# A change to a kernel

A Trainium2 kernel in raw Bass. Each change is traced through the code before it is run; then its result is given, and at the end why.

## The inputs

From the reference program:

~~~python
D_MODEL = 1024
BATCH = 1
SEQ = 512
DEPTH = 2
GRID_W = 64
CTX_LEN = 256
HEAD_DIM = 64
D_CONV = 512
CONV_K = 31
NA_HEADS = 8
NA_MAX_ROWS = 8
NA_COLS = 16
WA_HEADS = 8
WA_KV_HEADS = 2
WA_WINDOW = 128
WA_BLOCK = 128
ROPE_BASE = 10000.0
EPS = 1e-6
D_NA = NA_HEADS * HEAD_DIM
D_WA = WA_HEADS * HEAD_DIM
D_WA_KV = WA_KV_HEADS * HEAD_DIM
SPLIT_SIZES = (2 * D_CONV, D_CONV, D_NA, D_NA, D_NA, D_NA, D_WA, D_WA_KV, D_WA_KV, D_WA, 3 * D_MODEL)
D_IN = sum(SPLIT_SIZES)
SPLIT_POINTS = tuple(int(v) for v in np.cumsum(SPLIT_SIZES)[:-1])
SPLIT_STARTS = (0,) + SPLIT_POINTS
N_MIXERS = 2
LRU_WIDTH = 1280
LRU_BLOCKS = 10
LRU_BLOCK_W = LRU_WIDTH // LRU_BLOCKS
LRU_CONV = 4
LRU_C = 8.0
N_HEADS = 16
N_KV = 4
GROUP = N_HEADS // N_KV
N_BRANCH = 3
CMP_BLOCK = 32
CMP_STRIDE = 16
CMP_HIDDEN = 256
SEL_BLOCK = 64
N_SELECT = 8
WINDOW = 512
Q_BLOCK = 64
FORCED_BONUS = 1e4
NEG = -1e30
Q_COLS = N_HEADS * HEAD_DIM
KV_COLS = 2 * N_KV * HEAD_DIM
D_FF = 3072
FFN_CONV = 3
def setup_inputs(seed=0):
    out = dict(first_inputs(seed))
    for name, value in second_inputs(seed + 1).items():
        if name != "x":
            out[name + "_2"] = value
    return out
def setup_inputs(seed=0):
    import zlib
    import numpy as np
    out = dict(_drawn_inputs(seed))
    spreads = {}
    factors = {'norm_g': 8.0,
     'b_ada': 3.615,
     'conv_b': 8.0,
     'cln_g': 8.0,
     'cln_b': 8.0,
     'na_q_norm': 8.0,
     'na_k_norm': 8.0,
     'na_rpb': 8.0,
     'wa_q_norm': 8.0,
     'wa_k_norm': 8.0,
     'wa_sink': 8.0,
     'lru_gate_b_2': 180.096,
     'nsa_cmp_b1_2': 64.0,
     'ffn_conv_b_2': 30.648,
     'lru_norm_g_2': 64.0,
     'lru_conv_b_2': 64.0,
     'lru_gate_w_2': 47.424,
     'lru_a_param_2': 62.04,
     'nsa_norm_g_2': 8.0,
     'nsa_w_in_2': 3.337,
     'nsa_cmp_pos_2': 8.0,
     'nsa_cmp_w1_2': 5.437,
     'nsa_cmp_w2_2': 4.496,
     'nsa_w_out_2': 3.132,
     'ffn_norm_g_2': 8.0,
     'lru_w_in_2': 8.0,
     'lru_conv_w_2': 8.0,
     'lru_w_out_2': 8.0}
    for name, (base, spread) in spreads.items():
        noise = np.random.default_rng([zlib.crc32(name.encode()), seed]).standard_normal(out[name].shape)
        drawn = base * np.exp(spread * noise) if base else spread * noise
        out[name] = jnp.asarray(drawn.astype(out[name].dtype))
    for name, factor in factors.items():
        out[name] = (out[name] * factor).astype(out[name].dtype)
    return out
~~~

## The kernel

This version passes the check below. Parts that the changes do not touch are left out, as marked.

~~~python
import itertools
import math
from contextlib import ExitStack
import numpy as np
import concourse.bass as bass
from concourse import mybir
F32 = mybir.dt.float32
F32R = mybir.dt.float32r
ALU = mybir.AluOpType
ACT = mybir.ActivationFunctionType
AX = mybir.AxisListType
S = 512
# ... lines 13 to 36 left out
def listed(keys):
    out = []
    for k in keys:
        if isinstance(k, list):
            out += listed(k)
        elif k is not None:
            out.append(k)
    return out
class Events:
# ... lines 46 to 49 left out
        self.count, self.latest, self.at, self.seen = {}, {}, {}, {}
# ... lines 51 to 57 left out
    def did(self, name, *keys, by=1):
        n = self.count[name] = self.count.get(name, 0) + by
        self.latest[name.split("_")[0]] = (name, n)
        for k in keys:
            self.at.setdefault(k, []).append((name, n))
        return self.sem(name), by
    def here(self, who, key):
        if who in self.latest:
            self.at.setdefault(key, []).append(self.latest[who])
    def due(self, who, *keys):
        need, seen = {}, self.seen.setdefault(who, {})
        for k in listed(keys):
            for name, n in (self.known[k] if self.known is not None else ()):
                if n > seen.get(name, 0):
                    need[name] = seen[name] = n
        return [(self.sem(name), n) for name, n in sorted(need.items())]
class Ring:
# ... lines 75 to 77 left out
        self.slot, self.after = {}, {}
# ... lines 79 to 81 left out
    def release(self, name, *keys):
        i = self.slot[name]
        assert i not in self.idle
        self.idle.append(i)
# ... lines 86 to 98 left out
        self.banks, self.free, self.held, self.after = banks, free, {}, {}
    def take(self, name, which):
        self.held[name] = which
        self.after[name] = listed([self.free[i] for i in which])
# ... lines 103 to 159 left out
class Plan:
    def __init__(self, PS, STAT, T, U):
# ... lines 162 to 167 left out
        for L in range(2):
            self.mix(L)
# ... lines 170 to 178 left out
    def chunk(self, name, part, args):
        self.wj[name, part] = len(self.W)
        self.W.append(args)
# ... lines 182 to 188 left out
    def square(self, sq, k):
        self.tmp.take(("sqt", sq, k))
        self.tmp.release(("sqt", sq, k), ("sqm", sq, k))
# ... lines 192 to 234 left out
    def mix(self, L):
# ... lines 236 to 258 left out
            if (L, m) == (1, 1):
                self.mod_end(3)
            self.tmp.take(("csg", L, m))
            self.pairs.release(("cb", L, m), ("csg", L, m))
            self.win(("ca", L, m), L, 128 * m)
            self.pairs.release(("ca", L, m), ("glu", L, m))
            self.tmp.release(("csg", L, m), ("glu", L, m))
    def branch(self, L, br):
        cq, ck, cv, cg = (3584, 4096, 4224, 4352) if br else (1536, 2048, 2560, 3072)
        cm = 4864 + 1024 * (1 + br)
        nt, nst = (6 if L == 0 else 4), len(score_parts(L, br))
        def lin(kind, m, col):
            return [("lin", (kind, L, br, m), k, f"w_in{L}", (col + 128 * m) // 128, 8) for k in range(8)]
        def chain(kind, m):
            nm = (kind, L, br, m)
            if kind == "av":
                return {8: [("vev", nm)], 10: [("vt", nm)], 12: [("vout", nm)]} if br else {8: [("vev", nm)]}
            if kind == "ag":
                return {8: [("gev", nm)]}
            if kind == "mg":
                return {8: [("mgev", nm)]}
            c = {8: [("nrm1", nm)], 11: [("nrm2", nm)], 13 if br else 14: [("nrm3", nm)]}
            if br:
                c[15] = [("rot", nm)]
                c[16] = [("rot2", nm)]
            return c
        def tops(p, f):
            return [("max", L, br, p, f, j) for j in range(len(maxima(L, br)))]
        def rows(p, f):
            return [("tr", L, br, p, f, half) for half in range(2 if L == 0 else 1)]
        def used(p, f, among, after, pin):
            out = []
            for i in range(nst + 1):
                if i < nst:
                    out.append(("st", L, br, p, f, i))
                if i == 1 and br:
                    out.append(("es", L, br, p, f))
                if i:
                    out.append(("pv", L, br, p, f, i - 1))
                if i == after and among:
                    out.append(pin)
                if i >= after:
                    out += among[i - after:i - after + 1]
            return out + among[nst + 1 - after:] + ([("sink", L, br, p, f)] if br else []) + [("fin", L, br, p, f)]
        def heads(p):
            if p < 0:
                return []
            a, b = [None] * HOLDS[L][0], [None] * HOLDS[L][1]
            start = [5] + tops(0, 0) + a + rows(0, 0) + b if p == 0 else [2 if br else 4]
            ready = 19 if br else 23
            later = tops(p + 1, 0) if p < 3 else []
            return start + used(p, 0, tops(p, 1), 1, 0) + a + rows(p, 1) + b + used(p, 1, later, 3, ready) + (a + rows(p + 1, 0) + b[1:] if later else [])
        def woven(steps, at, first, last, extra):
            units = sum(isinstance(u, tuple) for u in extra)
            hold = sum(u is None for u in extra)
            held = min(1.0, 0.6 * (last - first) / max(hold, 1))
            when, t, n = {}, first, len(steps)
            for i, u in enumerate(extra):
                if u is None:
                    t, hold = t + held, hold - 1
                elif isinstance(u, int):
                    t = max(t, u)
                else:
                    t, units = t + max(0.0, last - t - held * hold) / units, units - 1
                    when.setdefault(min(n, int(t + 0.5)), []).append(u)
            out = []
            for i in range(n):
                out += [steps[i]] + at.pop(i + 1, []) + when.pop(i + 1, [])
            assert not when
            return out, {k - n: v for k, v in at.items()}
        def tapped(units, every, late=False):
            out, n = [], -every if late else 0
            for u in units:
                out.append(u)
                if u[0] == "lin" and not br:
                    n += 1
                    if n > 0 and int(n / every) > int((n - 1) / every) and taps:
                        out.append(taps.pop())
            return out
        taps = [("taps", L)] * (TAPS[L][0] - 2 * (3 - L) * TAPS[L][1])
# ... lines 339 to 353 stand in the diff
                    at.setdefault(len(steps) + k, []).extend(v)
                steps += lin(kind, m, col)
            n = len(steps)
# ... lines 357 to 364 stand in the diff
                    at.setdefault(n, []).extend(to)
                elif to and (ph > 1 or f == 0):
                    at.setdefault(1 if f else 18 if br else 23, []).extend(to)
            made, late = woven(steps, at, 0, n, heads(ph - 1))
            order += tapped(made, 3 if L == 0 else 5, ph > 0) + ([("gate", L, br, ph - 1, f) for f in range(2)] if ph else [])
        assert not late
        order += [("split", ("ag", L, br, m)) for m in range(4)]
        spots = iter(range(-2, 30))
        def beside(steps):
            out = list(steps)
            if L == 0 and not br and (i := next(spots)) >= 0:
                out += tick(i)
            return out
        def tick(i):
            return ([("modend", L, i // 8 - 2)] if i % 8 == 1 and i > 8 else []) + [("tick", i // 8 - 1, i % 8)]
        def merge(m):
            return lin("mg", m, cm) + [("mgev", ("mg", L, br, m))]
        def proj(m):
            nm = ("pj", L, br, m)
            return [("lin", nm, k, f"w_proj_{'c' if br else 'b'}{L}", m, 4) for k in range(4)] + [("pjev", nm)]
        if br:
            order += merge(4)
            for m in range(8):
# ... lines 388 to 394 stand in the diff
        conv = [[("ln1", L)], [("lnv", L)], [("ln2", L)], [("ln3", L), ("ln4", L, 0), ("ln4", L, 1), ("ln4", L, 2)]]
        for m in range(4):
            steps = lin("cg", m, 1024)
            order += beside(steps[0:2] + conv[m] + steps[2:] + [("cgev", ("cg", L, br, m))])
        order += [("ln4", L, 3)]
        for m in range(9):
            if m < 8:
                order += beside(lin("cm", m, 4864) + [("mgev", ("cm", L, br, m))])
            if m:
                nm = ("pa", L, br, m - 1)
                order += beside([("lin", nm, k, f"w_proj_a{L}", m - 1, 4) for k in range(4)] + [("paev", nm)])
        return order + (tick(30) + tick(31) + [("modend", L, 2)] if L == 0 else [])
    def attn(self, L, br):
        order = self.orders[L, br] = self.branch(L, br)
        for i in (2, 3):
            assert i in self.pairs.idle
        lent = self.pairs.lend([2, 3])
        p2, p3 = lent.slots
        B = self.banks[L, br] = Banks([p2[:, 0:512], p2[:, 512:1024], p3[:, 0:512], p3[:, 512:1024]],
                                      [lent.free[0], lent.free[0], lent.free[1], lent.free[1]])
        pt = self.pts[L, br] = Ring([0, 1])
        turn, tmp, pairs = 0, self.tmp, self.pairs
        for u in order:
            kind, nm = u[0], u[1]
            if kind == "lin":
                if u[2] == 0:
                    woven = nm[0] in ("ak", "aq", "av", "ag") or nm[0] == "mg" and nm[3] < 3 + br
                    self.linear(nm, [((u[3], u[4], 0, 128 * u[5], POOLED if woven and L and br else 1), list(range(u[5])))])
            elif kind == "nrm1":
                tmp.take((nm, "q"))
                tmp.take((nm, "s"))
                pairs.release(nm, (nm, "q"), (nm, "sq"))
            elif kind == "nrm2":
                pairs.take((nm, "p2"))
                tmp.take((nm, "y"))
            elif kind == "nrm3":
                pairs.release((nm, "p2"), (nm, "read"))
                tmp.release((nm, "y"), (nm, "y"))
                if not br:
                    tmp.release((nm, "s"), (nm, "y"))
            elif kind == "rot":
                pairs.take((nm, "p3"))
            elif kind == "rot2":
                pairs.release((nm, "p3"), (nm, "b"))
                tmp.release((nm, "s"), (nm, "y2"))
            elif kind == "out":
                if u[2] == 1:
                    tmp.release((nm, "q"), (nm, "out", 0), (nm, "out", 1))
            elif kind == "vev":
                tmp.take((nm, "v"))
                pairs.release(nm, (nm, "v"))
            elif kind == "vt":
                pairs.take((nm, "t"))
                tmp.release((nm, "v"), (nm, "t"))
            elif kind == "vout":
                pairs.release((nm, "t"), (nm, "out"))
            elif kind in ("gev", "mgev"):
                tmp.take((nm, "g"))
                pairs.release(nm, (nm, "g"))
            elif kind == "pjev":
                pairs.release(nm, ("yp",) + nm[1:] if br else ("y", L, 0, nm[3]))
                tmp.release((("mg",) + nm[1:], "g"), ("y", L, 2 * br, nm[3]))
            elif kind == "paev":
                pairs.release(nm, ("yc",) + nm[1:])
                tmp.release((("cm",) + nm[1:], "g"), ("y", L, 1, nm[3]))
            elif kind == "cgev":
                pairs.release(nm, ("cgs", L, nm[3]))
            elif kind == "tick":
                self.tick(*u[1:])
            elif kind == "modend":
                self.mod_end(u[2])
            elif kind == "split" and nm[3] == 0:
                pairs.give_back([2, 3], [listed(B.free[0:2]), listed(B.free[2:4])])
            elif kind == "ln1":
                pairs.take(("mean", L))
                pairs.release(("mean", L), ("cen", L))
                for m in range(4):
                    tmp.take(("csq", L, m))
                    tmp.release(("csq", L, m), ("csm", L, m))
            elif kind == "lnv":
# ... lines 475 to 500 left out
            elif kind == "gate":
                if u[4] == 1:
                    tmp.release((("ag", L, br, u[3]), "g"), ("gated", L, br, u[3], 0), ("gated", L, br, u[3], 1))
# ... lines 504 to 581 left out
    def unit(self, *u):
        self.norder.append(u)
# ... lines 584 to 598 left out
        elif u[0] in ("vt", "gt"):
            bank.take((u[1], "t"))
            tmp.release((u[1], "v"), (u[1], "t"))
        elif u[0] == "vout":
# ... lines 603 to 665 left out
    def nsa_projections(self):
        at = {(2, 4): [("const",)], (5, 3): [("gt", ("n", 20))], (5, 5): [("gl", 0)], (5, 7): [("gl", 1)], (6, 1): [("gl", 2)], (6, 3): [("gl", 3)],
              (12, 4): [("hid", 0)], (13, 0): [("c2", 0)], (13, 4): [("c2out", 0)], (16, 2): [("hid", 1)], (16, 6): [("c2", 1)], (17, 0): [("c2out", 1)]}
        for kv, i in ((0, 9), (1, 12)):
            for j in range(4):
                at.setdefault((i, 1 + 2 * j), []).append(("rr", kv, j))
        for kv, where in enumerate((((10, 2), (10, 6), (11, 2), (11, 6)), ((13, 2), (14, 2), (15, 2), (15, 6)))):
            for i, w in enumerate(where):
                at.setdefault(w, []).append(("w1", kv, i // 2, i % 2))
        for qt in range(4):
            for hf in range(2):
                at.setdefault((17 + qt, 2 + hf), []).extend([("c1", qt, hf), ("cadd", qt, hf)])
            at.setdefault((17 + qt, 4), []).append(("cexp", qt))
            at.setdefault((18 + qt, 1), []).append(("ct", qt))
            at.setdefault((18 + qt, 2), []).append(("cpt", qt))
        turns = [0, 1, 12, 16, 20, 2, 3, 8, 9, 4, 10, 11, 5, 13, 17, 6, 7, 14, 15, 18, 19]
        for i, m in enumerate(turns):
            if m in VALUES:
                at.setdefault((i + 1, 3), []).append(("vt", ("n", m)))
                at.setdefault((i + 1, 5), []).append(("vout", ("n", m)))
# ... lines 686 to 707 left out
    def nsa_scores(self):
        parts = [(g, qt, b, kt) for g in range(4) for qt in range(4) for b in range(2) for kt in range(qt + 1)]
        share, n = 0.0, len(parts)
        for i in range(n + 2):
# ... lines 712 to 727 left out
            if i % 2:
                for g, qt, b, kt in parts[max(i - 3, 0):i - 1]:
                    self.unit("pv", g, qt, b, kt)
                    if b == 0 and kt == 0:
                        self.unit("cv", g, qt)
                    if b == 1 and kt == qt:
                        self.unit("ev", g, qt)
def build(nc, t, out):
# ... lines 736 to 738 left out
    with ctx:
# ... lines 740 to 765 left out
        for L in range(2):
# ... lines 767 to 807 left out
        SM = sb("SM", [128, SM_N - SM_1])
# ... lines 809 to 855 left out
        did, due, here = E.did, E.due, E.here
# ... lines 857 to 948 left out
        def pe_square(pe, sq, k):
            ps, b = pairs.of(("sq", sq)), buf(("sqt", sq, k))
            for a0, n, c in RANGES[sq]:
                for w in due("pe", ("sqx", sq, k), pairs.after["sq", sq], ("co",)):
                    pe.wait_ge(*w)
                pe.matmul(ps[:, c:c + n], ones, b[:, a0:a0 + n], start=(k == 0), stop=(k == 7)).then_inc(*did("pe_sq", ("sqm", sq, k)))
# ... lines 955 to 1342 left out
        def moved(br, kind, dst, src, n):
            if br:
                return [(dst[:, 0:n], src[:, 0:n])]
            if kind == "aq":
# ... lines 1347 to 1350 left out
        def ranges_of(L, kind):
            return R768 if kind in ("ak", "av") else RX[L]
        def tokens(L, kind):
            return NT if kind in ("ak", "av") else NTK[L]
# ... lines 1355 to 1364 left out
        def queries_by(L, br, p, f):
            return [(("aq", L, br, p), "out", f), (("ak", L, br, 0), "out", p // 2) if br else (("ak", L, br, p), "out", f), ("kone", L, br)]
        def pe_step(pe, L, u):
# ... lines 1368 to 1370 left out
            if nm[0] == "pj":
                br, m = nm[2], nm[3]
                xh, xl, need = AGH[L, br][:, k, :], AGL[L, br][:, k, :], (("ag", L, br, k), "lo")
# ... lines 1374 to 1384 left out
        def pe_attn(pe, L, br):
            here("pe", ("attn", L, br))
            B = P.banks[L, br]
            for u in P.orders[L, br]:
# ... lines 1389 to 1392 left out
                elif u[0] == "vt":
# ... lines 1394 to 1410 left out
                elif u == ("split", ("ag", L, br, 0)):
# ... lines 1412 to 1484 left out
        def pe_mix_values(pe, L, br, u, B):
# ... lines 1486 to 1489 left out
            for i, (key, q0, n, c) in enumerate(parts[k]):
                b, g = key // 128, slot(br, p, f)
                for w in due("pe", ("ex",) + u[1:], (("av", L, br, 0 if br else p), "out"), ("vone", L, br), B.after["o", L, br, p, f] if k == 0 else None):
# ... lines 1493 to 1517 left out
        def act_attn(act, L, br):
# ... lines 1519 to 1521 left out
            tail = [("mg", L, br, m) for m in range(3 + br, 8)] + [("cm", L, br, m) for m in range(8)]
            act.preload_act_table_set("natural_log_exp_and_others")
            for u in P.orders[L, br]:
# ... lines 1525 to 1538 left out
                elif u[0] == "cgev":
                    for w in due("act", ("lin", nm), [(("ag", L, br, m), "lo") for m in range(4)]):
                        act.wait_ge(*w)
                    act.activation(CSG[L][:, nm[3], :], pairs.of(nm)[:, 0:ntk], ACT.Silu).then_inc(*did("act_gate", ("cgs", L, nm[3])))
                elif u[0] == "yhl":
                    k = u[2]
                    for w in due("act", ("y", L, 2, k), ("lin", ("mg", L, br, 7))):
# ... lines 1546 to 1549 left out
                elif u[0] == "vev":
                    for dst, src in moved(br, "av", buf((nm, "v")), pairs.of(nm), NT):
# ... lines 1552 to 1554 left out
                elif u[0] in ("gev", "mgev"):
# ... lines 1556 to 1558 left out
                    if nm not in tail:
# ... lines 1560 to 1604 left out
        def act_out(act, L, br, nm, f):
# ... lines 1606 to 1608 left out
            if kind == "ak":
# ... lines 1610 to 1612 left out
            if L and br:
                if kind == "ak":
# ... lines 1615 to 1621 left out
        def act_rows(act, L, br, u, B):
# ... lines 1623 to 1625 left out
            for w in due("act", ("rowt",) + u[1:], (("aq", L, br, p), "out", f)):
# ... lines 1627 to 1649 left out
        def dve_attn(dve, L, br, tg):
# ... lines 1651 to 1654 left out
            for u in P.orders[L, br]:
# ... lines 1656 to 1682 left out
                elif u[0] == "vout":
# ... lines 1684 to 1705 left out
                elif u[0] == "pjev" and not br:
                    m = nm[3]
                    for w in due("dve", ("lin", nm), (("mg",) + nm[1:], "g"), ("attnout", L, br), [("tap", 0, i, 30) for i in range(m - 4)] if L == 0 else None):
                        dve.wait_ge(*w)
                    dve.tensor_tensor(Y[L][:, m, :], buf((("mg",) + nm[1:], "g"))[:, 0:ntk], pairs.of(nm)[:, 0:ntk], ALU.mult).then_inc(*did("dve_y", ("y", L, 0, m)))
                elif u[0] in ("pjev", "paev"):
                    m, by, key = nm[3], ("cm" if u[0] == "paev" else "mg",) + nm[1:], "yc" if u[0] == "paev" else "yp"
# ... lines 1713 to 1724 left out
        def dve_norm(dve, L, br, nm):
            n = tokens(L, nm[0])
            q0, y, a, ps = buf((nm, "q")), buf((nm, "y")), buf((nm, "s")), pairs.of((nm, "p2"))
            gain = sm(f"wa_k{L}" if br else f"na_k{L}") if nm[0] == "ak" else QG[L, br][:, 0:1]
# ... lines 1729 to 1754 left out
        def dve_out(dve, L, br, nm, f):
            kind, p, n = nm[0], nm[3], tokens(L, nm[0])
            y = buf((nm, "q"))
            if kind == "ak":
# ... lines 1759 to 1779 left out
            elif t_ == 4:
                dve.tensor_reduce(mx[:, 4:6], ps.rearrange("p (a n) -> p a n", a=2), AX.X, ALU.max).then_inc(*did("dve_mx", ("mx",) + u[1:]))
                if br:
                    for w in due("dve", ("mx",) + u[1:]):
                        dve.wait_ge(*w)
                    dve.tensor_scalar(mx[:, 4:6], mx[:, 4:6], sm(f"sink{L}", 2 * p + f, 1), None, ALU.max).then_inc(*did("dve_mx", ("mxs", L, br, p, f, 1)))
            else:
                dve.tensor_reduce(mx[:, t_:t_ + 1], ps[:, 0:128 + window(br, t_)[0][1]], AX.X, ALU.max).then_inc(*did("dve_mx", ("mx",) + u[1:]))
        def dve_fin(dve, L, br, u):
            p, f = u[3:]
            g = slot(br, p, f)
            den, r = sums(L, br, u)
            for w in due("dve", ("r0",) + u[1:]):
                dve.wait_ge(*w)
            dve.tensor_tensor(den, den, r, ALU.mult).then_inc(*did("dve_fin", ("r1",) + u[1:]))
            for w in due("dve", ("r1",) + u[1:]):
                dve.wait_ge(*w)
            dve.scalar_tensor_tensor(r, den, -2.0, r, ALU.add, ALU.mult).then_inc(*did("dve_fin", ("r2",) + u[1:]))
            for w in due("dve", ("r2",) + u[1:]):
                dve.wait_ge(*w)
            dve.scalar_tensor_tensor(r, out_bank(L, f)[64 * g:64 * g + 64, :], -1.0, r, ALU.mult, ALU.mult).then_inc(*did("dve_fin", ("fin",) + u[1:]))
        def pool_attn(pool, L, br):
            ntk = NTK[L]
            pool_weights(pool, P.wj[("ak", L, br, 0), 0] + 1)
            here("pool", ("attn", L, br))
            for w in due("pool", ("attn", L, br)):
                pool.wait_ge(*w)
            pool.memset(VV[L, br][:, :, 64:128], 1.0).then_inc(*did("pool_set", ("vone", L, br)))
            if not br:
                pool_bias_by_query(pool, L, 0, ("attn", L, br))
                pool_bias_by_key(pool, L, 0, ("attn", L, br))
            for u in P.orders[L, br]:
                nm = u[1]
                if u[0] == "lin":
                    if u[2] == 0:
                        pool_weights(pool, ahead(nm))
                elif u[0] == "out" and not (L and br):
                    kind, p, n = nm[0], nm[3], tokens(L, nm[0])
                    y = buf((nm, "q"))
                    f = u[2]
                    if kind == "ak":
                        to = [(KA[L, br][64:128, 1, 0:n], 64, "p1")] if f else []
                    else:
                        to = [(QB[L, br][64:128, 1, 0:n], 64, "p1")] if f else [(QB[L, br][0:64, 0, 0:n], 0, "p0")]
                    for dst, at, key in to:
                        for w in due("pool", (nm, "y2") if br else (nm, "y"), scores_read(L, br, p - 1, f), ("turn", done["turn"])):
                            pool.wait_ge(*w)
                        done["turn"] += 1
                        pool.tensor_copy(dst, y[at:at + 64, 0:n]).then_inc(*did("pool_st", (nm, key), (nm, "out", f), ("turn", done["turn"])))
                elif u[0] == "tick":
                    pool_split(pool, [P.wj[("mod",) + u[1:], 0]])
                elif u[0] == "max" and not br and u[5] == 3 and (u[3], u[4]) != (3, 1):
                    pool_bias_by_query(pool, L, 2 * u[3] + u[4] + 1, [("mx", L, br, u[3], u[4], j) for j in range(4)])
                elif u[0] == "st" and not br and u[5] == 3 and (u[3], u[4]) != (3, 1):
                    pool_bias_by_key(pool, L, 2 * u[3] + u[4] + 1, [("ba", L, br, u[3], u[4], k) for k in (2, 3)])
                elif u == ("split", ("ag", L, br, 0)):
                    here("pool", ("attnout", L, br))
                elif u[0] == "gate":
                    p, f = u[3:]
                    sg = buf((("ag", L, br, p), "g"))[64 * f:64 * f + 64, :]
                    o = OO[L, br][64 * f:64 * f + 64, p, :]
                    both_ = [(by_col(o[:, 0:S]), natural(sg[:, 0:S]))] + ([(o[:, S:ntk], sg[:, S:ntk])] if ntk > S else []) if not br else [(o[:, 0:ntk], sg[:, 0:ntk])]
                    for dst, src in both_:
                        for w in due("pool", ("fin",) + u[1:], (("ag", L, br, p), "g"), ("turn", done["turn"])):
                            pool.wait_ge(*w)
                        done["turn"] += 1
                        pool.tensor_tensor(dst, dst, src, ALU.mult).then_inc(*did("pool_g", ("gated", L, br, p, f), ("turn", done["turn"])))
        def pool_bias_by_query(pool, L, h, freed):
            for w in due("pool", freed):
                pool.wait_ge(*w)
            pool.dma_start(BS[L][:, :, :], t[f"bs{L}"][h, :, :].rearrange("p (k n) -> p k n", k=4)).then_inc(*did("q_bs", ("stab", L, h), by=16))
        def pool_bias_by_key(pool, L, h, freed):
            for w in due("pool", freed):
                pool.wait_ge(*w)
            pool.dma_start(BT[L][:, :], t[f"bt{L}"][h, :, :]).then_inc(*did("q_bt", ("btab", L, h), by=16))
        def sp_attn(sp, L):
            sp_loads(sp, P.wj[("ak", L, 1, 0), 0] + 2)
            for w in due("sync", ("attn", L, 1)):
                sp.wait_ge(*w)
            sp.dma_start(RC[L][:, :], t["rope"][:, :]).then_inc(*did("q_rc", ("rope", L), by=16))
# ... lines 1860 to 1866 stand in the diff
            pe_conv(pe, L)
            pe_attn(pe, L, 0)
            pe_attn(pe, L, 1)
            for m in range(8):
                pe_linear(pe, ("wo", L, m), hsrc(L), RX[L], lambda k: ("yl", L, k))
                if m:
                    pe_square(pe, ("o", L), m - 1)
            here("pe", ("mix", L))
            if L == 0:
                pe_tick(pe, 3, 0)
            pe_square(pe, ("o", L), 7)
            if L == 0:
                for k in range(1, 6):
                    pe_tick(pe, 3, k)
        def act_mix(act, L):
            sq = "in" if L == 0 else ("o", 0)
            if L:
                act_rsqrt(act, ("root", sq), NT)
                act_rms(act, sq, HH[L], lambda k, q: MODS[L][:, k, q:q + 1], (1, P.wj[("cb", 1, 0), 0] + 1))
                act_split(act, P.wj[("ca", 1, 0), 0])
                act_mod_end(act, 3)
            act_conv(act, L)
            act_attn(act, L, 0)
            act_attn(act, L, 1)
            for m in range(8):
                act_split(act, ahead(("wo", L, m)))
                if m:
                    act_square(act, ("o", L), m - 1, ("x1", L, m - 1))
            act_square(act, ("o", L), 7, ("x1", L, 7))
            here("act", ("mix", L))
            for w in due("act", ("mix", L)):
                act.wait_ge(*w)
        def dve_mix(dve, L):
            sq = "in" if L == 0 else ("o", 0)
            if L:
                for q in range(2):
                    for w in due("dve", ("mods",), ("sm",)):
                        dve.wait_ge(*w)
                    dve.scalar_tensor_tensor(AB[:, :, q], MODS[L][:, 8:16, q], 1.0, sm(f"norm_g{L}"), ALU.add, ALU.mult).then_inc(*did("dve_ab", ("ab", L)))
                dve_rsqrt(dve, ("root", sq), pairs.of(("sq", sq)), NT, 1.0 / 1024, ("sqm", sq, 7))
                dve_rms(dve, sq, HH[L], HL[L], [("ab", L)] + [("x1", 0, m) for m in range(8)], lambda k, q: AB[:, k, q:q + 1], lambda k, q: MODS[L][:, k, q:q + 1], (1, P.wj[("cb", 1, 0), 0] + 1))
                dve_split(dve, P.wj[("ca", 1, 0), 0])
            tg = dve_taps(dve, L)
            dve_conv(dve, L, tg)
            dve_attn(dve, L, 0, tg)
            dve_attn(dve, L, 1, tg)
            for m in range(8):
                dve_split(dve, ahead(("wo", L, m)))
                for q, (a0, n, c) in enumerate(RX[L]):
                    for w in due("dve", ("lin", ("wo", L, m)), ("gates", L)):
                        dve.wait_ge(*w)
                    dve.scalar_tensor_tensor(xa(m, a0, n), pairs.of(("wo", L, m))[:, a0:a0 + n], MODS[L][:, 16 + m, q:q + 1], xa(m, a0, n), ALU.mult, ALU.add).then_inc(*did("dve_x1", ("x1", L, m)))
            here("dve", ("mix", L))
            for w in due("dve", ("mix", L)):
                dve.wait_ge(*w)
        def pool_mix(pool, L):
            pool_conv(pool, L)
            pool_attn(pool, L, 0)
            pool_attn(pool, L, 1)
            here("pool", ("mix", L))
            for w in due("pool", ("mix", L)):
                pool.wait_ge(*w)
        def pe_add_out(pe, sq, src, need):
            for m in range(8):
                pe_linear(pe, ("ao", sq, m), src, R512, need)
                if m:
                    pe_square(pe, sq, m - 1)
            if sq not in NEXT:
                pe_square(pe, sq, 7)
        def act_add_out(act, sq):
            for m in range(8):
                act_split(act, ahead(("ao", sq, m), len(P.parts["ao", sq, m]) - 1))
                if m:
                    act_next(act, sq, m - 1)
            act_next(act, sq, 7)
        def act_next(act, sq, m):
            if sq in NEXT:
                for w in due("act", ("x2", sq, m), ("lin", ("ao", sq, 0))):
                    act.wait_ge(*w)
                act.activation(XH[:, m, :], X[:, m, 0:S], ACT.Identity, scale=sm(NEXT[sq], m, 1)).then_inc(*did("act_h", ("xh", sq, m)))
# ... lines 1947 to 1989 left out
        def dve_ffn(dve, i):
            sq = FFN_IN[i]
            cw, cb = SM_AT[f"ffn_cw{i}"][0], SM_AT[f"ffn_cb{i}"][0]
            for m in range(24):
# ... lines 1994 to 1996 left out
                if m == 0:
                    dve_rsqrt(dve, ("root", sq), pairs.of(("sq", sq)), S, 1.0 / 1024, ("sqm", sq, 7))
# ... lines 1999 to 2097 left out
        def dve_lru(dve):
            dve_rsqrt(dve, ("root", LHN), pairs.of(("sq", LHN)), S, 1.0 / 1024, ("sqm", LHN, 7))
# ... lines 2100 to 2225 left out
        def pe_nsa(pe):
            here("pe", ("nsa",))
            for u in P.norder:
# ... lines 2229 to 2232 left out
                elif u[0] in ("vt", "gt"):
# ... lines 2234 to 2244 left out
                elif u[0] in ("cv", "pv"):
# ... lines 2246 to 2333 left out
        def pe_nsa_values(pe, u):
            g, qt = u[1:3]
            o = P.obank.of((g, qt))
            if u[0] == "cv":
# ... lines 2338 to 2459 left out
        def dve_nsa(dve):
            here("dve", ("nsa",))
            for u in P.norder:
                if u[0] == "lin" and u[2] == 2:
                    dve_split(dve, ahead(("n", u[1])))
                elif u[0] == "square":
                    dve_rsqrt(dve, ("root", NSN), pairs.of(("sq", NSN)), S, 1.0 / 1024, ("sqm", NSN, 7))
# ... lines 2467 to 2470 left out
                elif u[0] == "vout":
# ... lines 2472 to 2579 left out
        def dve_compressed(dve, u):
# ... lines 2581 to 2609 left out
            dve.scalar_tensor_tensor(sv[:, 48:64], sv[:, 32:48], RV[:, qt:qt + 1], GT0[:, 16 * qt:16 * qt + 16], ALU.mult, ALU.mult).then_inc(*did("dve_cs", ("cg", qt)))
            for w in due("dve", ("cg", qt)):
# ... lines 2612 to 2645 left out
        def dve_end(dve):
            dve_rsqrt(dve, ("root", LAST), pairs.of(("sq", LAST)), S, 1.0 / 1024, ("sqm", LAST, 7))
# ... lines 2648 to 2707 left out
        done.update(act=0, dve=0, pool=0, sync=0, turn=0)
# ... lines 2709 to 2714 left out
def pieces(v):
    out = []
    for _ in range(3):
        m, e = math.frexp(v)
        out.append(math.ldexp(round(m * 256) / 256, e))
# ... lines 2720 to 2856 left out
~~~

## The check

Each version is built for the chip and then run in the instruction-level simulator with its race detector on. The run must end, and the outputs must be finite and agree with the reference within bounds. A version can fail by a data race, a semaphore race, a deadlock, NaN or inf, wrong values, a read of memory that it has not written, or a refusal by the build. The simulator fills memory that was never written with NaN and refuses most reads of bytes that still belong to an earlier tile. The race detector takes semaphore waits and drains, with what follows from them, as order. Queue order serves between TensorE's matmuls and transposes, except in the row-tile case below; on another engine it does not order a compute instruction's write after an earlier compute instruction's read, whatever the distance. It also counts as data races, when nothing orders them, two engines on one PSUM bank and 32-partition quadrant, reads included; two matmuls from different row tiles of one tiling mode into one bank and quadrant; and two Pool instructions in which different Q7 cores both read or both write the same 16 partitions, the cores being counted from each operand's start partition. A wait on an engine's compute instruction covers its earlier compute instructions. Most reads of SBUF or PSUM bytes last written under another tensor's name are refused, padding included.

## Change 1, to the kernel above

~~~diff
--- before.py
+++ after.py
@@ -339,15 +339,15 @@
         order, late = [], {}
         for ph in range(5):
             if ph == 0:
-                chunks = [("ak", 0, ck), ("aq", 0, cq), ("av", 0, cv)]
+                chunks = [("ak", 0, ck), ("aq", 0, cq), ("av", 0, cv)] + ([] if br else [("ak", 1, ck)])
             elif ph < 4 and br:
                 chunks = [("aq", ph, cq), ("ag", ph - 1, cg), ("mg", ph - 1, cm)]
             elif ph < 4:
-                chunks = [("ak", ph, ck), ("aq", ph, cq), ("ag", ph - 1, cg), ("av", ph, cv)]
+                chunks = [("aq", ph, cq), ("ag", ph - 1, cg), ("av", ph, cv), ("ak", ph + 1, ck) if ph < 3 else ("mg", 0, cm)]
             elif br:
                 chunks = [("ag", 3, cg), ("mg", 3, cm)]
             else:
-                chunks = [("mg", 0, cm), ("ag", 3, cg), ("mg", 1, cm), ("mg", 2, cm)]
+                chunks = [("ag", 3, cg), ("mg", 1, cm), ("mg", 2, cm), ("mg", 3, cm)]
             steps, at = [], {k: list(v) for k, v in late.items()}
             for kind, m, col in chunks:
                 for k, v in chain(kind, m).items():
@@ -357,8 +357,8 @@
             if ph == 0:
                 at.setdefault(12 if br else 1, []).insert(0, ("set", L, br))
             if ph and not br:
-                at.setdefault(2, []).append(("vt", ("av", L, br, ph - 1)))
-                at.setdefault(3, []).append(("vout", ("av", L, br, ph - 1)))
+                at.setdefault(1, []).append(("vt", ("av", L, br, ph - 1)))
+                at.setdefault(2, []).append(("vout", ("av", L, br, ph - 1)))
             for f in range(2):
                 to = [("out", (kind, L, br, q), f) for kind in ("ak", "aq") for q in [ph - f if ph > 1 else ph] if q < 4 and (kind == "aq" or not br or q == 0)]
                 if ph == 0:
@@ -388,7 +388,7 @@
                 order += proj(m) + (merge(m + 5) if m < 3 else [])
                 order += [("yhl", L, k) for k in range(2 * m - 8, 2 * m - 6) if k >= 0]
             return order
-        tail = merge(3)
+        tail = []
         for m in range(8):
             tail += beside(proj(m)) + (beside(merge(m + 4)) if m < 4 else [])
         order += tapped(tail, 1.8) + taps
@@ -1860,7 +1860,7 @@
             sp.dma_start(PT[L, 1][0][:, 0:256], t["wmask"][:, :]).then_inc(*did("q_mk", ("wmask", L), by=16))
         def sp_lru(sp):
             sp_loads(sp, P.wj[("rx", 0), 0] + 2)
-            for w in due("sync", ("mix", 1)):
+            for w in due("sync", ("mix", 1), ("sqm", ("o", 1), 7)):
                 sp.wait_ge(*w)
             sp.dma_start(SM[:, :], t["sm"][:, SM_1:]).then_inc(*did("q_sm2", ("sm2",), by=16))
         def pe_mix(pe, L):
~~~

### Trace

**1. The hunks.**
- Chunk lists for `br == 0`: `ak` moves one phase ahead, closing phases 0 to 2. `mg 0` closes phase 3, and phase 4 becomes `ag3, mg1, mg2, mg3`. This touches the `pairs` slots, the `tmp` ring and the weight order.
- `vt`/`vout` of the previous `av` move from positions 2/3 to 1/2. This touches one `pairs` slot and one `tmp` slot.
- `tail = merge(3)` becomes `tail = []`. This affects tap pacing.
- `sp_lru`: the load of `SM` also waits on `("sqm", ("o", 1), 7)`.

**2. Is every chunk still issued once?** The `ak` chunks are 0 and 1 in phase 0, 2 in phase 1 and 3 in phase 2. The `aq` and `av` chunks run 0 to 3, and `ag` 0 to 3 falls in phases 1 to 4. The `mg` chunks are 0 in phase 3, 1 to 3 in phase 4, and 4 to 7 from `beside(merge(m + 4)) if m < 4`. Nothing is lost or doubled. `ak 0` stays first, so `P.wj[("ak", L, br, 0), 0]` still marks the start of the stream.

**3. Late entries.** With n = 32, an `ak` chunk at steps 24..31 puts `nrm1` at 32, `nrm2` at 35 and `nrm3` at 38. `woven` pops up to 32 and returns `{k - n: v}`, giving 3 and 6 in the next phase. `at` is seeded from `late`, so phase 1 has `nrm2` of `ak1` at 3 and `nrm3` at 6. In phases 3 and 4 the last chunk is an `mg` whose `mgev` falls at 32, so nothing carries over and `assert not late` holds.

**4. Are heads ready when read?** In phase 1, `aq1` occupies steps 0..7, with `nrm1` at 8, `nrm2` at 11 and `nrm3` at 14. The f = 0 outs for `ak1` and `aq1` sit at 23, after both `nrm3` entries. `tops(1, 0)` starts no earlier than `ready` = 23, and at equal positions `at` is emitted before `when`. The f = 1 outs of pair 1 are at position 1 of phase 2, and its `heads(1)` starts at 4. In phase 0, n is now 32, so the pair-0 outs are at 32, behind `nrm3` at 14 and 22. `heads(0)` starts at 5 of phase 1. The phases that carry heads had n = 32 before, so that weaving is the same. Producers precede users.

**5. Do the value transposes still follow their input?** `vev` of `av 0` is at 24 of phase 0, `vt` at 1 of phase 1 and `vout` at 2. `pv` comes from `heads`, at 5 or later (4 in later phases). `av 3` in phase 3 gives `vev` at 24, with `vt` at 1 of phase 4. The order holds.

**6. PSUM `pairs`.** `lend([2, 3])` takes two slots; assume slots 0 and 1 are what remains. In phase 1, `aq1` takes one at step 0. `vt` takes the other at 1, and `vout` frees it at 2. `nrm2` of `ak1` takes it at 3, and `nrm3` frees it at 6. `nrm1` of `aq1` frees the first at 8, before `ag0` takes one at step 8. `nrm2` of `aq1` takes the second at 11, and it is free at 14. `gev` at 16, `vev` at 24 and `nrm1` at 32 each release before the next chunk begins. The maximum is two. With `vt` left at 2 and `vout` at 3, `vout` would share position 3 with the carried-over `nrm2` and be placed after it, so three slots would be wanted. The second hunk therefore fits the first.

**7. `tmp` ring.** Could it run out? At 32 of phase 1 the live entries are `q` of `ak1`, `q` of `aq1`, `v` of `av1`, `g` of `ag0`, and `q`, `s` of `ak2`: six. The gates then free `g`; `vt` and the f = 1 outs at position 1 of phase 2 free three more. Phase 2 repeats this. Phase 0 reaches five, phase 3 five, and phase 4 five (`mg0`, `ag3`, `mg1..3`).

The old `br == 0` path needed about four. The unchanged `br == 1` path needs five after `merge(4)`, where `mg0..mg4` are live before `proj(0)`. The visible code therefore proves five slots. The ring length and `take` are in omitted lines, so the sixth stays open, and exhaustion would most likely stop the build.

**8. Reuse of `tmp` bytes.** `q` is released by `("out", 0)` and `("out", 1)`, `v` by `("t")`, and `g` by the gated events. These keys are unchanged and recorded by their consumers, so a longer hold adds no unordered overwrite.

**9. `mg 3` in phase 4.** `act_attn` still lists it in `tail` (`range(3 + br, 8)`), so it takes the tail form of the gate although attention units may still follow. If that form uses another function set, the cost is table loads: the Trainium skill says a compiler pass places a load before every activation that needs one. The lines after `if nm not in tail` are omitted. Its consumer waits on `(("mg",) + nm[1:], "g")`. In `attn`, `woven` matters only for `L and br`, so the pooled choice is untouched.

**10. Tap pacing and a self-wait.** Could `pjev` wait on taps that the Vector queue issues later? For L = 0, phase 0 goes from 24 to 32 linears, so from 8 to 10 taps. Before `pjev` 5 the tail has 56 linears instead of 64, about 31 taps instead of 35. The total there is about 77 against 79. `pjev` 5 needs only tap group i = 0, and `pjev` 7 needs groups 0 to 2. The `taps` total is hidden, but a shift of two or three units is unlikely to cross that line. `spots` is unaffected, since `merge(3)` was never under `beside`.

**11. The `SM` load.** `here("pe", ("mix", L))` stands before `pe_square(pe, ("o", L), 7)`, so `("mix", 1)` does not cover that matmul's read of `("sqt", ("o", 1), 7)`. The new release order can move that square to another slot, which may lie under `SM`. The key is recorded by `did("pe_sq", ("sqm", sq, k))`, whose matmul completes after its operand read. Does it deadlock? The square needs `x1` and the square's writer, none of which needs `sm2`, and the earlier weight loads are issued before the wait. There is no cycle. The Trainium skill says engine-attached updates fire on completion, so this wait orders the DMA write after the read.

**12. Weighing.** No printed line shows a fault. The riskiest new access is the DMA into `SM` against the last square, closed by the added `("sqm", ("o", 1), 7)`. The remaining doubts are the sixth `tmp` slot (a build refusal) and another buffer overlaying a shifted slot (a race). Both rest on omitted lines. The forecast is a pass.

Verdict before the run: it passes the check (chance of passing: 75 in 100).

### Result

The version passed the check.

## Why change 1 passed

A near version failed with a data race:

~~~text
RaceCondition: Single-core race (core 0)
WRITE(SM) without proper synchronization with prior op READ(T4) which is PE instruction #7996, but this WRITE is only synchronized with PE instructions through #7995. The current op is SDMA packets on HWDGE queue of SP (qSPDynamicHW) engines 0,1,2,3,4,5,6,7,8,9,10,11,12,13,14,15 (#269 on engine 0).
Prior Instruction I-9162 :  PE Matmult wait:S[s_act_sq]>=30 out=[dt.float32@PS_set:[[4096, 128], [1, 512]]] in=[dt.float32@T4_set:[[768, 128], [1, 512]], dt.float32@CO_set+128:[[512, 128], [1, 128]]] start_tensor_calc=False stop_tensor_calc=True tile_size=(128, 128) tile_position=(0, 0)  update:S[s_pe_sq]++1
[cut]
~~~

From that version to this one:

~~~diff
--- before.py
+++ after.py
@@ -1861,5 +1861,5 @@
         def sp_lru(sp):
             sp_loads(sp, P.wj[("rx", 0), 0] + 2)
-            for w in due("sync", ("mix", 1)):
+            for w in due("sync", ("mix", 1), ("sqm", ("o", 1), 7)):
                 sp.wait_ge(*w)
             sp.dma_start(SM[:, :], t["sm"][:, SM_1:]).then_inc(*did("q_sm2", ("sm2",), by=16))
~~~

The weakest place is the load of `SM`. `sp_lru` sends `sp.dma_start(SM[:, :], t["sm"][:, SM_1:])`, and the near version's message shows that these bytes also serve `T4`, read by PE instruction #7996.

The old wait `("mix", 1)` does not reach that instruction. In `pe_mix`, `here("pe", ("mix", L))` stands before `pe_square(pe, ("o", L), 7)`, and `here` records only the latest PE increment so far. The message agrees: the write is ordered "only ... through #7995". #7996 has `stop_tensor_calc=True` and updates `s_pe_sq`, so it is likely the k = 7 square of `("o", 1)`. ACT and Vector call `here` after their last work, so PE is the gap.

The added key `("sqm", ("o", 1), 7)` is recorded by `did("pe_sq", ("sqm", sq, k))` on that matmul itself. The rule, from the check's text and the message, is that a DMA write must be ordered after an engine's earlier compute read by a semaphore wait or a drain, with what follows from them. The Trainium skill adds that an engine-attached update fires on completion. The square depends on nothing loaded by this DMA, so the wait closes no cycle.

Why this square now sits in `T4` is likely the new take and release order of the `tmp` ring that the moved `ak` and `mg` chunks cause; the `Ring` lines are left out.

The trace in hindsight. The forecast was right. Step 11 decided it: it found `here` before the last square, suspected that the square's slot lies under `SM`, and closed it with the added key. The near run confirms the overlap, naming `T4`.

Step 8 is false in "`g` by the gated events": that holds for `ag`, but an `mg` buffer's `g` is released by `("y", L, 2 * br, nm[3])`. The event is the consumer's all the same.

Recounts hold: six `tmp` entries at 32 of phase 1, and 77 against 79 taps before `pjev` 5.

Steps 7, 9 and 10 rested on left-out lines (ring length, tail gate form, tap total), and step 6 assumed two free `pairs` slots. The pass settles these for the simulator: the sixth entry fits. The chip is not run.

To carry over. When a change reorders takes and releases in a ring whose slots share bytes with a later load, check that the load's wait covers the last reader of every slot, including readers issued after the phase marker it waits on.
